# A change to a kernel

A Trainium2 kernel in Tile for eight cores. Each change is traced through the code before it is run; then its result is given, and at the end why.

## The inputs

From the reference program:

~~~python
D_MODEL = 2048
BATCH = 1
SEQ = 512
DEPTH = 1
HEAD_DIM = 128
ATTN_HEADS = 8
ATTN_KV_HEADS = 2
ATTN_WIDTH = ATTN_HEADS * HEAD_DIM
KV_WIDTH = ATTN_KV_HEADS * HEAD_DIM
DN_HEADS = 8
DN_KEY_DIM = 128
DN_VAL_DIM = 128
DN_KEY_WIDTH = DN_HEADS * DN_KEY_DIM
DN_VAL_WIDTH = DN_HEADS * DN_VAL_DIM
MIX_WIDTH = ATTN_WIDTH + DN_VAL_WIDTH
N_DIR = 2
DN_QKV_WIDTH = 2 * DN_KEY_WIDTH + DN_VAL_WIDTH
IN_WIDTH = ATTN_WIDTH + 2 * KV_WIDTH + DN_QKV_WIDTH + DN_VAL_WIDTH + 2 * N_DIR * DN_HEADS
SHORT_CONV = 3
FFN_CONV = 3
D_FF = 5632
GRID_W = 64
ROPE_THETA = 10000.0
Q_BLOCK = 128
DN_CHUNK = 64
NORM_EPS = 1e-6
N_MOD = 6
kernel_name = "hymba_axial_gqa_gated_deltanet_convffn_adaln"
_drawn_inputs = setup_float32
def setup_float32(seed: int = 0) -> dict:
    key = jax.random.key(0)
    ks = jax.random.split(key, 17)
    f32 = jnp.float32
    nrm = lambda k_, shape, s: jax.random.normal(k_, shape, f32) * s
    x = jax.random.normal(ks[0], (BATCH, SEQ, D_MODEL), f32)
    c = jax.random.normal(ks[1], (BATCH, D_MODEL), f32)
    w_ada = nrm(ks[2], (DEPTH, D_MODEL, N_MOD * D_MODEL), D_MODEL ** -0.5)
    b_ada = nrm(ks[3], (DEPTH, N_MOD * D_MODEL), 0.02)
    w_in = nrm(ks[4], (DEPTH, D_MODEL, IN_WIDTH), D_MODEL ** -0.5)
    attn_q_norm = 1.0 + nrm(ks[5], (DEPTH, HEAD_DIM), 0.02)
    attn_k_norm = 1.0 + nrm(ks[6], (DEPTH, HEAD_DIM), 0.02)
    dn_conv_w = nrm(ks[7], (DEPTH, SHORT_CONV, DN_QKV_WIDTH), SHORT_CONV ** -0.5)
    dn_A_log = jnp.log(jax.random.uniform(ks[8], (DEPTH, N_DIR, DN_HEADS), f32, 1.0, 16.0))
    dt = jnp.exp(jax.random.uniform(ks[9], (DEPTH, N_DIR, DN_HEADS), f32,
                                    float(np.log(1e-3)), float(np.log(1e-1))))
    dn_dt_bias = dt + jnp.log(-jnp.expm1(-dt))
    dn_norm_w = 1.0 + nrm(ks[10], (DEPTH, DN_VAL_DIM), 0.02)
    w_out = nrm(ks[11], (DEPTH, MIX_WIDTH, D_MODEL), MIX_WIDTH ** -0.5)
    w_up = nrm(ks[12], (DEPTH, D_MODEL, 2 * D_FF), D_MODEL ** -0.5)
    w_ffn_conv = nrm(ks[13], (DEPTH, FFN_CONV, 2 * D_FF), FFN_CONV ** -0.5)
    b_ffn_conv = nrm(ks[14], (DEPTH, 2 * D_FF), 0.02)
    w_down = nrm(ks[15], (DEPTH, D_FF, D_MODEL), D_FF ** -0.5)
    final_norm = 1.0 + nrm(ks[16], (D_MODEL,), 0.02)
    return {"x": x, "c": c, "w_ada": w_ada, "b_ada": b_ada, "w_in": w_in,
            "attn_q_norm": attn_q_norm, "attn_k_norm": attn_k_norm, "dn_conv_w": dn_conv_w,
            "dn_A_log": dn_A_log, "dn_dt_bias": dn_dt_bias, "dn_norm_w": dn_norm_w,
            "w_out": w_out, "w_up": w_up, "w_ffn_conv": w_ffn_conv, "b_ffn_conv": b_ffn_conv,
            "w_down": w_down, "final_norm": final_norm}
def setup_float32(seed=0):
    import zlib
    import numpy as np
    out = dict(_drawn_inputs(seed))
    spreads = {}
    factors = {'attn_q_norm': 8.0,
     'attn_k_norm': 8.0,
     'dn_norm_w': 7.012,
     'b_ffn_conv': 4.912,
     'final_norm': 2.906}
    for name, (base, spread) in spreads.items():
        noise = np.random.default_rng([zlib.crc32(name.encode()), seed]).standard_normal(out[name].shape)
        drawn = base * np.exp(spread * noise) if base else spread * noise
        out[name] = __import__('jax').numpy.asarray(drawn.astype(out[name].dtype))
    for name, factor in factors.items():
        out[name] = (out[name] * factor).astype(out[name].dtype)
    return out
def setup_inputs():
    return {k: jnp.asarray(v).astype(jnp.bfloat16) for k, v in setup_float32(0).items()}
~~~

## The kernel

This version passes the check below.

~~~python
import math
import ml_dtypes
import numpy as np
import concourse.bass as bass
from concourse import mybir
AF = mybir.ActivationFunctionType
ALU = mybir.AluOpType
BF = mybir.dt.bfloat16
F32 = mybir.dt.float32
MUL, ADD, SUB, MAX, MIN = ALU.mult, ALU.add, ALU.subtract, ALU.max, ALU.min
P = 128
S = 512
D = 2048
KT = 16
EPS = 1e-6
HD = 128
FW = 704
AW = 1024
KVW = 256
HOFF = KT * 2 * 704 * 2
KB = 1024
UPSEG = ((0, 704, 0), (640, 704, 704), (0, 640, 768))
def upcol(i):
    return i * P if i < 5 else (768 + (i - 5) * P if i < 10 else 640)
def input_shard_spec():
    return {"w_down": (None, ("core_a", "core_b", "hbm"), None)}
def _consts():
    i = np.arange(P)
    k, j = i[:, None], i[None, :]
    blk = 16
    kb, jb = k // blk, j // blk
    c = {}
    c["ident"] = (k == j)
    c["ones"] = np.ones((P, P))
    c["cmF"] = (k > j)
    c["cmB"] = (k < j)
    c["triF"] = (k <= j)
    c["triB"] = (k >= j)
    c["negF"] = np.where(k > j, -30000.0, 0.0)
    c["negB"] = np.where(k < j, -30000.0, 0.0)
    c["bdF"] = (kb == jb) & (k < j)
    c["bdB"] = (kb == jb) & (k > j)
    c["obF"] = kb < jb
    c["obB"] = kb > jb
    rot = np.zeros((P, P))
    for base in (0, 64):
        for a in range(32):
            rot[base + 32 + a, base + a] = -1.0
            rot[base + a, base + 32 + a] = 1.0
    c["rot"] = rot
    c["bsum"] = (k % 16) == (j % 16)
    names = list(c)
    arr = np.concatenate([np.asarray(c[n], np.float32) for n in names], axis=1)
    pos = np.arange(S)
    inv = 10000.0 ** (-np.arange(0, 64, 2, dtype=np.float32) / 64.0)
    ar = (pos // 64).astype(np.float32)[:, None] * inv
    ac = (pos % 64).astype(np.float32)[:, None] * inv
    cosT = np.concatenate([np.cos(ar), np.cos(ar), np.cos(ac), np.cos(ac)], 1).T
    sinT = np.concatenate([np.sin(ar), np.sin(ar), np.sin(ac), np.sin(ac)], 1).T
    arr = np.concatenate([arr, cosT, sinT], axis=1)
    return names, arr.astype(ml_dtypes.bfloat16)
M2K = {"P1": "w1", "Q1": "x1", "OT": "x2", "G1": "x0", "N": "w0", "NT": "w1", "H1": "w2", "NT2": "w3", "N2": "w5",
       "HH": "x0", "zv": "x1", "nw": "x2", "qdec": "x3", "Aq": "x4", "kdec": "x5",
       "Q2": "x6", "P2": "x7", "Q4": "x8", "P4": "x9", "G2": "x10", "Q8": "x11", "G4": "x12", "G8": "x13",
       "EB1": "x8", "EQ1": "x9", "EOT": "x10", "H2": "x6", "NT4": "x7",
       "ET": "x14", "zk": "x15", "keg": "x16", "ktv": "x17"}
M2K = {k: (v[0], int(v[1:])) for k, v in M2K.items()}
WOFF = {"dk": 84, "dq": 88, "dv": 92, "av": 96, "ak": 100, "aq": 104, "dz": 108, "gt": 112}
SILU, LNEXP = "silu_and_others", "natural_log_exp_and_others"
def kernel(tc, ins, outs):
    nc = tc.nc
    ctx_pools = []
    def pool(name, bufs=1, psum=False):
        g = tc.psum_pool(name=name, bufs=bufs) if psum else tc.sbuf_pool(name=name, bufs=bufs)
        p = g.__enter__()
        ctx_pools.append(g)
        return p
    pid = nc.sync.partition_id()
    vpid = nc.vector.partition_id()
    cst = pool("cst")
    M = pool("M")
    wk = pool("wk")
    psA = pool("psA", 3, True)
    psB = pool("psB", 3, True)
    psH = pool("psH", 1, True)
    psO = pool("psO", 1, True)
    dn = pool("dn")
    PS = {"mm": psA, "t": psB, "h": psH, "o": psO}
    def mt_(name, shape, off, dt=BF):
        return M.tile(shape, dt, name=name, offset=int(off * KB))
    def mm(out, lhsT, rhs, start=True, stop=True):
        return nc.tensor.matmul(out, lhsT, rhs, start=start, stop=stop)
    NOSYNC = mybir.DependencyInfo(mybir.DependencyClass.NoSync, mybir.DependencyReason.DATA)
    table = {"cur": None, "pre": None, "since": []}
    def use_table(need):
        if table["cur"] == need:
            return
        p = nc.scalar.preload_act_table_set(need)
        for i in table["since"]:
            tc.add_manual_dep(p.ins, i.ins.name, NOSYNC, reason="act table order")
        if table["pre"] is not None:
            tc.add_manual_dep(p.ins, table["pre"].ins.name, NOSYNC, reason="act table order")
        table.update(cur=need, pre=p, since=[])
    def act(out, in_, f, **kw):
        need = {AF.Silu: SILU, AF.Exp: LNEXP, AF.Ln: LNEXP}.get(f)
        if need:
            use_table(need)
        i = nc.scalar.activation(out, in_, f, **kw)
        if need:
            tc.add_manual_dep(i.ins, table["pre"].ins.name, NOSYNC, reason="act table order")
            table["since"].append(i)
        return i
    def after(i, *prev):
        for p in prev:
            tc.add_manual_dep(i.ins, p.ins.name, NOSYNC, reason="queue order")
        return i
    def warm(n, rhs, tag, *prev):
        ps = bankf(tag)
        for _ in range(n):
            i = after(mm(ps[:], ident, rhs), *prev)
        return i
    wl = [None, None]
    lastld = [None]
    def load(out, in_):
        i = nc.sync.dma_start(out=out, in_=in_)
        if lastld[0] is not None:
            tc.add_manual_dep(i.ins, lastld[0].ins.name, NOSYNC, reason="load order")
        lastld[0] = i
        return i
    def bankf(tag="mm"):
        return PS[tag].tile([P, S], F32, name=tag, tag=tag)
    def bankh(tag="t"):
        return PS[tag].tile([P, 1024], BF, name=tag, tag=tag)
    V = nc.vector
    G = nc.gpsimd
    flip = [0]
    def evac(out, in_):
        flip[0] ^= 1
        if flip[0]:
            return V.tensor_copy(out, in_)
        return act(out, in_, AF.Copy)
    use_table(SILU)
    names, arr = _consts()
    NCONST = arr.shape[1]
    cdram = nc.inline_tensor(arr, name="kconsts")
    ctile = cst.tile([P, len(names) * P], BF, name="ctile")
    C = {n: ctile[:, i * P:(i + 1) * P] for i, n in enumerate(names)}
    o0 = len(names) * P
    o1 = o0
    rope = mt_("rope", [P, 2 * S], 74)
    cosT, sinT = rope[:, 0:S], rope[:, S:2 * S]
    identt = cst.tile([P, P], BF, name="identt")
    ident = identt[:]
    bs16 = C["bsum"][:, 0:16]
    GRP = [list(range(8))]
    modr = cst.tile([32, P], F32, name="modr")
    mod2r = cst.tile([64, P], F32, name="mod2r")
    kvall = mt_("kvall", [P, 8, 2 * P], 76)
    x_in = ins["x"]
    crow = cst.tile([KT, P], BF, name="crow")
    load(crow[:], ins["c"][0].rearrange("(k p) -> k p", p=P))
    nc.scalar.dma_start(out=identt[:], in_=cdram[:, 0:P])
    badaR = cst.tile([6, 256], BF, name="badaR")
    xt = mt_("xt", [P, 4, D], 121)
    for t in range(3):
        load(xt[:, t, :], x_in[0, t * P:(t + 1) * P, :])
        if t == 0:
            load(badaR[:], ins["b_ada"][0].rearrange("(j r c) -> j r c", j=6, r=8)[:, bass.ds(pid, 1), :].squeeze(1))
    wada_v = ins["w_ada"][0].rearrange("(k p) (j r c) -> p k j r c", p=P, j=6, r=8)
    ada_t = {}
    def load_ada(j, off):
        ada_t[j] = mt_(f"ada{j}", [P, KT, 256], off)
        load(ada_t[j][:], wada_v[:, :, j, bass.ds(pid, 1), :].squeeze(2))
    load_ada(1, 137)
    load_ada(0, 145)
    load(xt[:, 3, :], x_in[0, 3 * P:4 * P, :])
    win = ins["w_in"][0].rearrange("(k p) c -> p k c", p=P)
    QKV0 = AW + 2 * KVW
    Z0 = QKV0 + 3072
    G0 = Z0 + 1024
    wq = {}
    def load_w(name, base, idx, n=P, after=None):
        t = mt_("w_" + name, [P, KT, n], WOFF[name])
        if after is not None:
            V.tensor_copy(t[0:1, 0, 0:1], after)
        load(t[:], win[:, :, bass.ds(idx * n + base, n)] if idx is not None else win[:, :, base:base + n])
        wq[name] = t
    load_w("gt", G0, None, 32)
    rowsT = cst.tile([P, P], BF, name="rowsT")
    V.memset(rowsT[:], 0.0)
    load(rowsT[0:9, :], ins["dn_conv_w"][0].rearrange("t (a h c) -> (t a) h c", a=3, h=8)[:, bass.ds(pid, 1), :].squeeze(1))
    load(rowsT[9:10, :], ins["attn_q_norm"][0:1, :])
    load(rowsT[10:11, :], ins["attn_k_norm"][0:1, :])
    dtb = cst.tile([P, 16], BF, name="dtb")
    load(dtb[:], ins["dn_dt_bias"].rearrange("a b c -> a (b c)").to_broadcast([P, 16]))
    alog = cst.tile([P, 16], BF, name="alog")
    load(alog[:], ins["dn_A_log"].rearrange("a b c -> a (b c)").to_broadcast([P, 16]))
    identf = cst.tile([P, P], F32, name="identf")
    V.tensor_copy(identf[:], ident)
    cc_g = tc.collective(replica_groups=GRP, shared_outs=[modr[:], kvall[:], mod2r[:]], sems=3)
    cc = cc_g.__enter__()
    def allgather(cc, dst, src, pat, sem, acq):
        inc = cc.remote_dma_broadcast_einops(dst, src, remote_sem=sem, repeat=pat)
        cc.wait_inc(sem, inc, acquire=[acq])
    def alltoall(cc, dst, src, pat, sem, acq):
        inc = cc.remote_dma_broadcast_einops(dst, src, remote_sem=sem, rearrange=pat)
        cc.wait_inc(sem, inc, acquire=[acq])
    pt = bankh()
    nc.tensor.transpose(pt[:, 0:KT], crow[:], ident[0:KT, 0:KT])
    cT = cst.tile([P, KT], BF, name="cT")
    act(cT[:], pt[:, 0:KT], AF.Silu)
    use_table(LNEXP)
    def mod_send(js, nm, recv, sem, tag, *prev):
        n = len(js) * 2
        m = cst.tile([P, n], F32, name=nm)
        ps = PS[tag].tile([P, n], F32, name=tag, tag=tag)
        for a, j in enumerate(js):
            for t in range(2):
                for k in range(KT):
                    after(mm(ps[:, a * 2 + t:a * 2 + t + 1], ada_t[j][:, k, t * P:(t + 1) * P], cT[:, k:k + 1], k == 0, k == KT - 1), *prev)
        for a, j in enumerate(js):
            V.tensor_tensor(m[:, a * 2:a * 2 + 2], ps[:, a * 2:a * 2 + 2], bview[:, j, :], ADD)
        ps = PS[tag].tile([n, P], F32, name=tag, tag=tag)
        last = nc.tensor.transpose(ps[:], m[:], identf[:])
        mt = cst.tile([n, P], F32, name=nm + "t")
        V.tensor_copy(mt[:], ps[:])
        allgather(cc, recv[:], mt[:], "R f p -> S (R f) p", sem, recv[:])
        return mt, last
    def mod_recv(n, recv, tag):
        ps = PS[tag].tile([P, 8, n], F32, name=tag, tag=tag)
        wl[0] = nc.tensor.transpose(ps[:].rearrange("p r f -> p (r f)"), recv[:], identf[0:8 * n, 0:8 * n])
        return ps
    ss = cst.tile([P, 8], F32, name="ss")
    rx = cst.tile([P, 4], F32, name="rx")
    hn1 = mt_("hn1", [P, KT, S], 0)
    HX = 1152
    def x_norm(t):
        junk = mt_("junk", [P, D], 24)
        act(junk[:, 0:HX], xt[:, t, 0:HX], AF.Square, accum_out=ss[:, 2 * t:2 * t + 1])
        junk2 = mt_("junk2", [P, D], 32)
        V.scalar_tensor_tensor(junk2[:, HX:D], xt[:, t, HX:D], 1.0, xt[:, t, HX:D], MUL, MUL, accum_out=ss[:, 2 * t + 1:2 * t + 2])
        V.tensor_tensor(rx[:, t:t + 1], ss[:, 2 * t:2 * t + 1], ss[:, 2 * t + 1:2 * t + 2], ADD)
        act(rx[:, t:t + 1], rx[:, t:t + 1], AF.Ln, scale=1.0 / D, bias=epsc(nc, cst, EPS))
        act(rx[:, t:t + 1], rx[:, t:t + 1], AF.Exp, scale=-0.5)
        i = V.tensor_scalar(xt[:, t, :], xt[:, t, :], rx[:, t:t + 1], None, MUL)
        if t == 3:
            after(i, shi)
        for k2 in range(2):
            pt = bankh("mm")
            for u in range(8):
                k = k2 * 8 + u
                i = nc.tensor.transpose(pt[:, u * P:(u + 1) * P], xt[:, t, k * P:(k + 1) * P], ident)
                after(i, w3 if t == 3 else w0)
            wl[1:] = [i]
            if t < 3:
                evac(hn1[:, k2 * 8:k2 * 8 + 8, t * P:(t + 1) * P], pt[:].rearrange("p (u c) -> p u c", u=8))
            else:
                for u in range(8):
                    k = k2 * 8 + u
                    o = hn1[:, k, t * P:(t + 1) * P]
                    if u % 5 in (1, 3):
                        act(o, pt[:, u * P:(u + 1) * P], AF.Identity, scale=sc1[:, k:k + 1], bias=sh1[:, k:k + 1])
                    else:
                        V.tensor_scalar(o, pt[:, u * P:(u + 1) * P], sc1[:, k:k + 1], sh1[:, k:k + 1], MUL, ADD)
    w0 = warm(12, xt[:, 0, 0:S], "o")
    for t in range(3):
        x_norm(t)
    pt = bankh()
    nc.tensor.transpose(pt[:, 0:6], badaR[:, 0:128], ident[0:6, 0:6])
    nc.tensor.transpose(pt[:, 6:12], badaR[:, 128:256], ident[0:6, 0:6])
    badaT = cst.tile([P, 12], F32, name="badaT")
    V.tensor_copy(badaT[:], pt[:, 0:12])
    bview = badaT[:].rearrange("p (t j) -> p j t", t=2)
    mod1t, mlast = mod_send([1, 0], "mod1", modr, cc.sems[0], "h")
    hold = mod1t[0:1, 0:1]
    load_w("dk", QKV0 + 1024, pid, after=hold)
    load(ctile[:], cdram[:, 0:o1])
    load_w("dq", QKV0, pid)
    load_w("dv", QKV0 + 2048, pid)
    kvh = pid // 4
    load_w("ak", AW, kvh)
    load_w("av", AW + KVW, kvh)
    ropek = mt_("ropek", [P, 2 * P], 30)
    load(ropek[:, 0:P], cdram[:, bass.ds((pid % 4) * P + o1, P)])
    load(ropek[:, P:2 * P], cdram[:, bass.ds((pid % 4) * P + o1 + S, P)])
    load(rope[:], cdram[:, o1:o1 + 2 * S])
    load_w("aq", 0, pid)
    load_w("dz", Z0, pid)
    nwb = cst.tile([P, P], BF, name="nwb")
    load(nwb[:], ins["dn_norm_w"][0:1, :].to_broadcast([P, P]))
    load_ada(2, 60)
    wout = mt_("wout", [P, 2, D], 113)
    load(wout[:], ins["w_out"][0].rearrange("(u r p) c -> p u r c", u=2, r=8)[:, :, bass.ds(pid, 1), :].squeeze(2))
    xown = mt_("xown", [64, D], 80)
    xv = x_in[0].rearrange("(t r q) c -> t r q c", t=4, r=8)
    for t in range(4):
        load(xown[t * 16:(t + 1) * 16, :], xv[t, bass.ds(pid, 1), :, :].squeeze(0))
    load_ada(4, 36)
    load_ada(3, 44)
    load_ada(5, 52)
    modp = mod_recv(4, modr, "h")
    sc1 = cst.tile([P, KT], F32, name="sc1")
    sh1 = cst.tile([P, KT], F32, name="sh1")
    V.tensor_scalar(sc1[:].rearrange("p (r t) -> p r t", t=2), modp[:, :, 0:2], 1.0, None, ADD)
    shi = V.tensor_copy(sh1[:].rearrange("p (r t) -> p r t", t=2), modp[:, :, 2:4])
    warm(4, xt[:, 0, 0:S], "o", mlast)
    for k in range(KT):
        o = hn1[:, k, 0:3 * P]
        if k % 3 == 1:
            act(o, o, AF.Identity, scale=sc1[:, k:k + 1], bias=sh1[:, k:k + 1])
        else:
            V.tensor_scalar(o, o, sc1[:, k:k + 1], sh1[:, k:k + 1], MUL, ADD)
    w3 = warm(5, xt[:, 0, 0:S], "o", wl[0])
    x_norm(3)
    warm(5, xt[:, 0, 0:S], "o", wl[1])
    pt = bankh()
    nc.tensor.transpose(pt[:, 0:P], rowsT[:], ident)
    vec = cst.tile([P, 12], F32, name="vec")
    V.tensor_copy(vec[:], pt[:, 0:12])
    pj = {}
    def proj(n):
        pj[n] = bankf()
        for k in range(KT):
            mm(pj[n][:], wq[n][:, k, :], hn1[:, k, :], k == 0, k == KT - 1)
    def proj_tok(n, tag, *prev):
        pp = bankf(tag)
        for t in range(4):
            for k in range(KT):
                after(mm(pp[:, t * P:(t + 1) * P], hn1[:, k, t * P:(t + 1) * P], wq[n][:, k, :], k == 0, k == KT - 1), *prev)
        return pp
    pg = PS["h"].tile([P, 4, 32], F32, name="h", tag="h")
    for t in range(4):
        for k in range(KT):
            mm(pg[:, t, :], hn1[:, k, t * P:(t + 1) * P], wq["gt"][:, k, :], k == 0, k == KT - 1)
    proj("dk")
    y = mt_("gy", [P, 4, 32], 19, F32)
    V.tensor_scalar(y[:, :, 0:16], pg[:, :, 0:16], -1.0, None, MUL)
    V.tensor_tensor(y[:, :, 16:32], pg[:, :, 16:32], dtb[:].unsqueeze(1).to_broadcast([P, 4, 16]), ADD)
    ya = mt_("gya", [P, 4, 32], 19.5, F32)
    V.scalar_tensor_tensor(ya[:], y[:], -1.0, y[:], MUL, MAX)
    expA = dn.tile([P, 16], F32, name="expA")
    act(expA[:], alog[:], AF.Exp)
    act(ya[:], ya[:], AF.Exp, scale=-1.0)
    act(ya[:], ya[:], AF.Ln, bias=1.0)
    V.scalar_tensor_tensor(y[:], y[:], 0.0, ya[:], MAX, ADD)
    bg = mt_("bg", [P, 2, 4, 16], 20, F32)
    act(bg[:, 0], y[:, :, 0:16], AF.Exp, scale=-1.0)
    V.scalar_tensor_tensor(bg[:, 1], y[:, :, 16:32], -1.0, expA[:].unsqueeze(1).to_broadcast([P, 4, 16]), MUL, MUL)
    beta = dn.tile([P, 2, 4], F32, name="beta")
    gb = dn.tile([P, 2, 4], BF, name="gb")
    for d in range(2):
        V.tensor_copy(gb[:, d, :].unsqueeze(2), bg[:, 1, :, bass.ds(vpid + d * 8, 1)])
        V.tensor_copy(beta[:, d, :].unsqueeze(2), bg[:, 0, :, bass.ds(vpid + d * 8, 1)])
    gbf = dn.tile([P, 2, 4], F32, name="gbf")
    V.tensor_copy(gbf[:], gb[:])
    def conv_silu(a, n):
        cdg = mt_("cdg", [P, 3, P], {"dk": 22.5, "dq": 23.25, "dv": 32}[n])
        for i in range(3):
            after(V.tensor_scalar(cdg[:, i, :], ident, vec[:, i * 3 + a:i * 3 + a + 1], None, MUL), shi)
        xc = wk.tile([P, S], BF, name="xc", tag="xg", bufs=2)
        if n == "dk":
            V.tensor_copy(xc[:], pj[n][:])
        else:
            act(xc[:], pj[n][:], AF.Copy)
        pc_ = bankf()
        mm(pc_[:], cdg[:, 1, :], xc[:], True, False)
        mm(pc_[:, 1:S], cdg[:, 0, :], xc[:, 0:S - 1], False, False)
        mm(pc_[:, 0:S - 1], cdg[:, 2, :], xc[:, 1:S], False, True)
        o = mt_("sl_" + n, [P, S], 16 + a)
        act(o[:], pc_[:], AF.Silu)
        return o
    def l2n(src, name, off, cadd, tag="t"):
        sq = wk.tile([P, S], BF, name="sq", tag="sq", bufs=2)
        V.tensor_tensor(sq[:], src[:], src[:], MUL)
        pn = bankf(tag)
        mm(pn[:], C["ones"], sq[:])
        rr = wk.tile([P, S], F32, name="rr", tag="ctmp", bufs=3)
        act(rr[:], pn[:], AF.Ln, bias=epsc(nc, cst, EPS))
        rb = wk.tile([P, S], BF, name="rb", tag="rb", bufs=2)
        act(rb[:], rr[:], AF.Exp, scale=-0.5, bias=epsc(nc, cst, cadd))
        o = mt_(name, [P, S], off)
        wl[0] = V.tensor_tensor(o[:], src[:], rb[:], MUL)
        return o
    def m2k(nm):
        where, slot = M2K[nm]
        return mt_(nm, [P, 2, 4, P], {"w": 84, "x": 121}[where] + slot * 2)
    DIRS = ("F", "B")
    OTHER = ("B", "F")
    slk = conv_silu(1, "dk")
    kn = l2n(slk, "kn", 28, 0.0)
    kni = wl[0]
    pc = PS["h"].tile([P, 16], F32, name="h", tag="h")
    mm(pc[:, 0:4], C["triF"], gb[:, 0, :])
    mm(pc[:, 4:8], C["triB"], gb[:, 1, :])
    mm(pc[:, 8:16], C["ones"], gb[:].rearrange("p d n -> p (d n)"))
    gct = dn.tile([P, 16], F32, name="gct")
    V.tensor_copy(gct[:], pc[:])
    dif = dn.tile([P, 8], F32, name="dif")
    V.tensor_tensor(dif[:], gct[:, 8:16], gct[:, 0:8], SUB)
    egc = dn.tile([P, 24], F32, name="egc")
    act(egc[:, 0:16], gct[:], AF.Exp)
    act(egc[:, 16:24], dif[:], AF.Exp)
    ET = m2k("ET")
    egr = []
    for d in range(2):
        tg = mt_("tg", [P, 4, P], 133 + 2 * d)
        for n in range(4):
            V.tensor_scalar(tg[:, n, :], C["tri" + DIRS[d]], gbf[:, d, n:n + 1], None, MUL)
        tgf = tg[:].rearrange("p n c -> p (n c)")
        pe = bankf("t")
        mm(pe[:], C["cm" + DIRS[d]], tgf, True, False)
        mm(pe[:].rearrange("p (n c) -> p n c", n=4), ident, C["neg" + DIRS[d]].unsqueeze(1).to_broadcast([P, 4, P]), False, True)
        act(ET[:, d].rearrange("p n c -> p (n c)"), pe[:], AF.Exp)
        pe = bankf("o")
        mm(pe[:], C["ones"], tgf)
        e = mt_(f"egr{d}", [P, S], 20.5 + d)
        act(e[:], pe[:], AF.Exp)
        egr.append(e)
    EB1, EQ1, EOT = m2k("EB1"), m2k("EQ1"), m2k("EOT")
    ETb = m2k("G8")
    for d in range(2):
        for n in range(4):
            V.tensor_scalar(ETb[:, d, n, :], ET[:, d, n, :], beta[:, d, n:n + 1], None, MUL)
    pt = bankh("h")
    for d in range(2):
        for n in range(4):
            o = (d * 4 + n) * P
            nc.tensor.transpose(pt[:, o:o + P], ETb[:, d, n, :], ident)
    ptv = pt[:].rearrange("p (d n c) -> p d n c", d=2, n=4)
    for d in range(2):
        bdm = C["bd" + DIRS[d]].unsqueeze(1).to_broadcast([P, 4, P])
        bdt = C["bd" + OTHER[d]].unsqueeze(1).to_broadcast([P, 4, P])
        G.tensor_tensor(EB1[:, d], ETb[:, d], bdm, MUL)
        V.tensor_tensor(EQ1[:, d], ptv[:, d], bdt, MUL)
    kk = bankf("t")
    for n in range(4):
        c = slice(n * P, (n + 1) * P)
        mm(kk[:, c], kn[:, c], kn[:, c])
    kkb = wk.tile([P, S], BF, name="kkb", tag="xg", bufs=2)
    act(kkb[:], kk[:], AF.Copy)
    kk4 = kkb[:].rearrange("p (n c) -> p n c", n=4)
    P1, Q1, OT, G1 = m2k("P1"), m2k("Q1"), m2k("OT"), m2k("G1")
    idb = ident.unsqueeze(1).to_broadcast([P, 4, P])
    for d in range(2):
        V.tensor_tensor(Q1[:, d], kk4, EQ1[:, d], MUL)
        V.tensor_tensor(P1[:, d], kk4, EB1[:, d], MUL)
    for d in range(2):
        obt = C["ob" + OTHER[d]].unsqueeze(1).to_broadcast([P, 4, P])
        V.tensor_tensor(EOT[:, d], ptv[:, d], obt, MUL)
    for d in range(2):
        V.tensor_tensor(G1[:, d], idb, P1[:, d], SUB)
        V.tensor_tensor(OT[:, d], kk4, EOT[:, d], MUL)
    def prod(dst, L, Rr, add=None):
        for d in range(2):
            ps = bankf("t")
            if add is not None and d == 1:
                mm(ps[:], ident, add[:, d].rearrange("p n c -> p (n c)"), True, False)
            for n in range(4):
                mm(ps[:, n * P:(n + 1) * P], L[:, d, n, :], Rr(n) if callable(Rr) else Rr[:, d, n, :], add is None or d == 0, (n == 3) if add is not None and d == 1 else True)
            o = dst[:, d].rearrange("p n c -> p (n c)")
            if d == 0 and add is not None:
                V.tensor_tensor(o, ps[:], add[:, d].rearrange("p n c -> p (n c)"), ADD)
            elif d == 0:
                V.tensor_copy(o, ps[:])
            else:
                act(o, ps[:], AF.Copy)
        return dst
    ktv = mt_("ktv", [P, 8, P], 155)
    keg, kdec = m2k("keg"), m2k("kdec")
    Q2 = prod(m2k("Q2"), P1, Q1)
    P2 = prod(m2k("P2"), Q1, P1)
    pt = bankh("h")
    for n in range(4):
        nc.tensor.transpose(pt[:, n * P:(n + 1) * P], kn[:, n * P:(n + 1) * P], ident)
    V.tensor_copy(ktv[:, 0:4, :].rearrange("p n c -> p (n c)"), pt[:, 0:S])
    for d in range(2):
        for n in range(4):
            V.tensor_scalar(keg[:, d, n, :], ktv[:, n, :], egc[:, d * 4 + n:d * 4 + n + 1], None, MUL)
            G.tensor_scalar(kdec[:, d, n, :], ktv[:, n, :], egc[:, 16 + d * 4 + n:16 + d * 4 + n + 1], None, MUL)
    Q4 = prod(m2k("Q4"), P2, Q2)
    P4 = prod(m2k("P4"), Q2, P2)
    G2 = prod(m2k("G2"), Q2, G1, add=G1)
    Q8 = prod(m2k("Q8"), P4, Q4)
    G4 = prod(m2k("G4"), Q4, G2, add=G2)
    G8 = prod(m2k("G8"), Q8, G4, add=G4)
    NN = prod(m2k("N"), OT, G8)
    NT = prod(m2k("NT"), G8, OT)
    H1 = m2k("H1")
    for d in range(2):
        V.tensor_tensor(H1[:, d], idb, NN[:, d], SUB)
    NT2 = prod(m2k("NT2"), NN, NT)
    N2 = prod(m2k("N2"), NT, NN)
    H2 = prod(m2k("H2"), NT2, H1, add=H1)
    NT4 = prod(m2k("NT4"), N2, NT2)
    HH = prod(m2k("HH"), NT4, H2, add=H2)
    proj("dq")
    proj("dv")
    slq = conv_silu(0, "dq")
    slv = conv_silu(2, "dv")
    qn = l2n(slq, "qn", 33, math.log(128 ** -0.5), "h")
    pt = bankh("h")
    for n in range(4):
        nc.tensor.transpose(pt[:, n * P:(n + 1) * P], slv[:, n * P:(n + 1) * P], ident)
    V.tensor_copy(ktv[:, 4:8, :].rearrange("p n c -> p (n c)"), pt[:, 0:S])
    qk = bankf("h")
    for n in range(4):
        c = slice(n * P, (n + 1) * P)
        mm(qk[:, c], kn[:, c], qn[:, c])
    Aq = m2k("Aq")
    qdec = m2k("qdec")[:].rearrange("p d n c -> p d (n c)")
    for d in range(2):
        V.tensor_tensor(Aq[:, d].rearrange("p n c -> p (n c)"), qk[:], ET[:, d].rearrange("p n c -> p (n c)"), MUL)
        G.tensor_tensor(qdec[:, d], qn[:], egr[d][:], MUL)
    def norm_rope(pp, n, gi, cos, sin, out, *prev):
        sq = wk.tile([P, S], BF, name="sq", tag="sq", bufs=2)
        act(sq[:, 0:n], pp, AF.Square)
        xg = wk.tile([P, S], BF, name="xg", tag="xg", bufs=2)
        V.tensor_scalar(xg[:, 0:n], pp, vec[:, gi:gi + 1], None, MUL)
        pn = bankf()
        mm(pn[:, 0:n], C["ones"], sq[:, 0:n])
        rr = wk.tile([P, S], F32, name="rr", tag="ctmp", bufs=3)
        act(rr[:, 0:n], pn[:, 0:n], AF.Ln, scale=1.0 / HD, bias=epsc(nc, cst, EPS))
        rb = wk.tile([P, S], BF, name="rb", tag="rb", bufs=2)
        act(rb[:, 0:n], rr[:, 0:n], AF.Exp, scale=-0.5)
        pr = bankf()
        mm(pr[:, 0:n], C["rot"], xg[:, 0:n])
        t1 = wk.tile([P, S], BF, name="t1", tag="t1", bufs=2)
        V.tensor_tensor(t1[:, 0:n], pr[:, 0:n], sin, MUL)
        t2 = wk.tile([P, S], BF, name="t2", tag="rb", bufs=2)
        G.tensor_tensor(t2[:, 0:n], xg[:, 0:n], cos, MUL)
        V.tensor_tensor(t1[:, 0:n], t1[:, 0:n], t2[:, 0:n], ADD)
        after(V.tensor_tensor(out, t1[:, 0:n], rb[:, 0:n], MUL), *prev)
    hn1q = mt_("hn1q", [P, KT, P], 24)
    after(V.tensor_copy(hn1q[:], hn1[:, :, bass.ds((vpid % 4) * P, P)]), kni)
    pkv = PS["mm"].tile([P, 2 * P], F32, name="mm", tag="mm")
    for k in range(KT):
        mm(pkv[:, 0:P], wq["ak"][:, k, :], hn1q[:, k, :], k == 0, k == KT - 1)
    for k in range(KT):
        mm(pkv[:, P:2 * P], hn1q[:, k, :], wq["av"][:, k, :], k == 0, k == KT - 1)
    kvs = cst.tile([P, 2 * P], BF, name="kvs")
    act(kvs[:, P:2 * P], pkv[:, P:2 * P], AF.Copy)
    norm_rope(pkv[:, 0:P], P, 10, ropek[:, 0:P], ropek[:, P:2 * P], kvs[:, 0:P])
    allgather(cc, kvall[:], kvs[:], "R p f -> S p R f", cc.sems[1], kvall[:])
    zv = prod(m2k("zv"), G8, lambda n: ktv[:, 4 + n, :])
    zk = prod(m2k("zk"), G8, keg)
    nw = m2k("nw")
    for d in range(2):
        ps = bankf("t")
        for n in range(4):
            mm(ps[:, n * P:(n + 1) * P], zk[:, d, n, :], HH[:, d, n, :])
        o = nw[:, d].rearrange("p n c -> p (n c)")
        if d == 0:
            V.tensor_scalar(o, ps[:], -1.0, None, MUL)
        else:
            act(o, ps[:], AF.Copy, scale=-1.0)
    ro = {n: mt_("ro_" + n, [P, S], o) for n, o in (("ak", 68), ("aq", 69))}
    av = dn.tile([P, 4, P], BF, name="av")
    cpk = V.tensor_copy(ro["ak"][:].rearrange("p (r c) -> p r c", r=4), kvall[:, bass.ds((vpid // 4) * 4, 4), 0:P])
    cpv = V.tensor_copy(av[:], kvall[:, bass.ds((vpid // 4) * 4, 4), P:2 * P])
    oF = bankf("o")
    st = [None, None]
    stb = [None, None]
    for step in range(4):
        for d in range(2):
            n = step if d == 0 else 3 - step
            c = slice(n * P, (n + 1) * P)
            pv = PS["t"].tile([P, P], F32, name="t", tag="t")
            mm(pv[:], HH[:, d, n, :], zv[:, d, n, :], True, step == 0)
            if step > 0:
                mm(pv[:], nw[:, d, n, :], stb[d][:], False, True)
            vn = dn.tile([P, P], BF, name="vn", tag=f"vn{d}", bufs=2)
            vi = V.tensor_scalar(vn[:], pv[:], beta[:, d, n:n + 1], None, MUL)
            if step < 3:
                pss = PS["t"].tile([P, P], F32, name="t", tag="t")
                mm(pss[:], kdec[:, d, n, :], vn[:])
                nst = dn.tile([P, P], F32, name="st", tag=f"st{d}", bufs=2)
                nsb = dn.tile([P, P], BF, name="stb", tag=f"stb{d}", bufs=2)
                if step == 0:
                    V.tensor_copy(nsb[:], pss[:])
                    act(nst[:], pss[:], AF.Copy)
                else:
                    gl = egc[:, 8 + d * 4 + n:8 + d * 4 + n + 1]
                    V.scalar_tensor_tensor(nsb[:], st[d][:], gl, pss[:], MUL, ADD)
                    if step < 2:
                        V.scalar_tensor_tensor(nst[:], st[d][:], gl, pss[:], MUL, ADD)
            if step > 0:
                mm(oF[:, c], qdec[:, d, c], stb[d][:], False, False)
            mm(oF[:, c], Aq[:, d, n, :], vn[:], step == 0 and d == 0, step == 3 and d == 1)
            if step < 3:
                st[d], stb[d] = nst, nsb
    wu_v = ins["w_up"][0].rearrange("(k p) (u r c) -> p k u r c", p=P, u=2, r=8)
    KA = 7
    wupA = mt_("wupA", [P, KA, 2 * FW], 16)
    V.tensor_copy(wupA[0:1, 0, 0:1], kvs[0:1, 0:1])
    for lo, hi, o in UPSEG:
        load(wupA[:, :, o:o + hi - lo], wu_v[:, 0:KA, 0 if o == 0 else 1, bass.ds(pid, 1), lo:hi].squeeze(2))
    ffR = cst.tile([4, 2 * FW], BF, name="ffR")
    wfc = ins["w_ffn_conv"][0].rearrange("t (u r c) -> t u r c", u=2, r=8)
    bfc = ins["b_ffn_conv"].rearrange("o (u r c) -> o u r c", u=2, r=8)
    for lo, hi, o in UPSEG:
        u = 0 if o == 0 else 1
        load(ffR[0:3, o:o + hi - lo], wfc[:, u, bass.ds(pid, 1), lo:hi].squeeze(1))
        load(ffR[3:4, o:o + hi - lo], bfc[:, u, bass.ds(pid, 1), lo:hi].squeeze(1))
    fnb = cst.tile([P, 256], BF, name="fnb")
    fnv = ins["final_norm"].rearrange("(e o c) -> e o c", e=8, o=1)
    for e in range(8):
        load(fnb[e * 16:(e + 1) * 16, :], fnv[e].to_broadcast([16, 256]))
    proj("aq")
    norm_rope(pj["aq"][:], S, 9, cosT, sinT, ro["aq"][:], cpk, cpv)
    pz = proj_tok("dz", "h")
    Pm = mt_("Pm", [P, 4, S], 70)
    mx = dn.tile([P, 4], F32, name="mx")
    sm = dn.tile([P, 4], F32, name="sm")
    scl = HD ** -0.5
    sc = []
    for t in range(4):
        ps = bankf("t" if t == 3 else "mm")
        sci = mm(ps[:], ro["aq"][:, t * P:(t + 1) * P], ro["ak"][:])
        sc.append(sci)
        mxi = V.reduce_max(mx[:, t:t + 1], ps[:], axis=mybir.AxisListType.X)
        V.tensor_scalar(mx[:, t:t + 1], mx[:, t:t + 1], -scl, None, MUL)
        act(Pm[:, t, :], ps[:], AF.Exp, scale=scl, bias=mx[:, t:t + 1], accum_out=sm[:, t:t + 1])
        V.reciprocal(sm[:, t:t + 1], sm[:, t:t + 1])
        V.tensor_scalar(Pm[:, t, :], Pm[:, t, :], sm[:, t:t + 1], None, MUL)
    zc = wk.tile([P, S], F32, name="zc", tag="ctmp", bufs=3)
    after(V.tensor_scalar(zc[:], pz[:], -40.0, None, MAX), mxi)
    zs = dn.tile([P, 4, P], BF, name="zs")
    after(V.tensor_tensor(zs[:], pz[:].rearrange("p (t c) -> p t c", t=4), nwb[:].unsqueeze(1).to_broadcast([P, 4, P]), MUL), mxi)
    act(zc[:], zc[:], AF.Exp, scale=-1.0)
    act(zc[:], zc[:], AF.Ln, bias=1.0)
    zg = wk.tile([P, S], BF, name="zg", tag="rb", bufs=2)
    act(zg[:], zc[:], AF.Exp, scale=-1.0)
    V.tensor_tensor(zs[:].rearrange("p t c -> p (t c)"), zs[:].rearrange("p t c -> p (t c)"), zg[:], MUL)
    mod2t, ml = mod_send([2, 4, 3, 5], "mod2", mod2r, cc.sems[2], "t", sc[3])
    wp = warm(5, hn1[:, 0, :], "h", ml)
    cc_g.__exit__(None, None, None)
    so = dn.tile([P, 4], F32, name="so")
    for t in range(4):
        sq = wk.tile([P, P], BF, name="sqo", tag="sqo", bufs=2)
        act(sq[:], oF[:, t * P:(t + 1) * P], AF.Square, accum_out=so[:, t:t + 1])
    act(so[:], so[:], AF.Ln, scale=1.0 / HD, bias=epsc(nc, cst, EPS))
    act(so[:], so[:], AF.Exp, scale=-0.5)
    mod2p = mod_recv(8, mod2r, "t")
    m2 = cst.tile([P, 4, KT], F32, name="m2")
    V.tensor_copy(m2[:].rearrange("p a (r t) -> p a r t", t=2), mod2p[:].rearrange("p r (a t) -> p a r t", a=4))
    V.tensor_scalar(m2[:, 1, :], m2[:, 1, :], 1.0, None, ADD)
    gt1, sc2, sh2, gt2 = [m2[:, a, :] for a in range(4)]
    def row_bcast(dst, col, tag, after):
        for q in range(4):
            ps = bankf(tag)
            for u in range(4):
                m = q * 4 + u
                b_ = mm(ps[:, u * P:(u + 1) * P], col[:, m:m + 1].to_broadcast([P, P]), ident)
                tc.add_manual_dep(b_.ins, after.ins.name, NOSYNC, reason="after the exchanges")
            act(dst[:, q * S:(q + 1) * S], ps[:], AF.Copy)
    PT = mt_("PT", [P, 4, S], 74)
    for k2 in range(2):
        pt = bankh("mm")
        for u in range(2):
            kb = k2 * 2 + u
            for t in range(4):
                after(nc.tensor.transpose(pt[:, u * S + t * P:u * S + (t + 1) * P], Pm[:, t, kb * P:(kb + 1) * P], ident), wp)
        evac(PT[:, k2 * 2:k2 * 2 + 2, :].rearrange("p a b -> p (a b)"), pt[:])
    po = bankf()
    for kb in range(4):
        pvi = mm(po[:], av[:, kb, :], PT[:, kb, :], kb == 0, kb == 3)
    mixT = [cst.tile([P, S], BF, name=f"mixT{i}") for i in range(2)]
    m0i = V.tensor_copy(mixT[0][:], po[:])
    mixo = dn.tile([P, 4, P], BF, name="mixo")
    pt = bankh("t")
    for t in range(4):
        V.scalar_tensor_tensor(mixo[:, t, :], oF[:, t * P:(t + 1) * P], so[:, t:t + 1], zs[:, t, :], MUL, MUL)
        nc.tensor.transpose(pt[:, t * P:(t + 1) * P], mixo[:, t, :], ident)
    V.tensor_copy(mixT[1][:], pt[:, 0:S])
    hT = cst.tile([P, KT, 64], F32, name="hT")
    pt = bankh("h")
    for m in range(KT):
        after(nc.tensor.transpose(pt[:, m * 64:(m + 1) * 64], xown[:, m * P:(m + 1) * P], ident[0:64, 0:64]), pvi)
    act(hT[:].rearrange("p m t -> p (m t)"), pt[:], AF.Copy)
    ffc = cst.tile([P, 11, 4], F32, name="ffc")
    pt = PS["mm"].tile([P, 11, 4], BF, name="mm", tag="mm")
    for i in range(11):
        nc.tensor.transpose(pt[:, i, :], ffR[:, upcol(i):upcol(i) + P], ident[0:4, 0:4])
    V.tensor_copy(ffc[:], pt[:])
    wupB = mt_("wupB", [P, KT - KA, 2 * FW], 16 + KA * 2.75)
    V.tensor_copy(wupB[0:1, 0, 0:1], mod2t[0:1, 0:1])
    def load_wupB(seg):
        for lo, hi, o in seg:
            load(wupB[:, :, o:o + hi - lo], wu_v[:, KA:KT, 0 if o == 0 else 1, bass.ds(pid, 1), lo:hi].squeeze(2))
    load_wupB(UPSEG[:2])
    finO = [mt_(f"finO{t}", [P, D], 84 + 4 * t) for t in range(4)]
    hnr = mt_("hnr", [P, 4, 8, KT, 16], 0)
    with tc.collective(replica_groups=GRP, shared_outs=[*[f[:] for f in finO], hnr[:]], sems=8) as cc:
        lastev = [None]
        def out_tile(t):
            dpo = mt_("dpoO", [P, D], 60 + 4 * t)
            for q in range(4):
                ps = bankf(("mm", "t")[q % 2])
                for i in range(2):
                    mm(ps[:], mixT[i][:, t * P:(t + 1) * P], wout[:, i, q * S:(q + 1) * S], i == 0, i == 1)
                lastev[0] = evac(dpo[:, q * S:(q + 1) * S], ps[:])
            alltoall(cc, finO[t][:], dpo[:], "R (S q) c -> S (R q) c", cc.sems[t], finO[t][:])
        def out_reduce(t):
            ph = PS["mm"].tile([P, KT, 16], F32, name="mm", tag="mm")
            for m in range(KT):
                i0 = mm(ph[:, m, :], finO[t][:, m * P:(m + 1) * P], bs16)
            hv = hT[:, :, t * 16:(t + 1) * 16]
            hg = mt_("hg", [P, KT, 16], 141 + t, F32)
            V.tensor_tensor(hg[:], ph[:], gt1.unsqueeze(2).to_broadcast([P, KT, 16]), MUL)
            i3 = V.tensor_tensor(hv, hv, hg[:], ADD)
            hsq = mt_("hsq", [P, KT, 16], 133 + t)
            hs = mt_("hs", [P, KT, 16], 137 + t, F32)
            i1 = act(hsq[:], hv, AF.Square)
            (V if t < 2 else G).tensor_tensor(hs[:], hv, sc2.unsqueeze(2).to_broadcast([P, KT, 16]), MUL)
            return hsq, hs, (i0, i1, i3)
        def norm2(t, hsq, hs, own, nxt):
            pn = PS["h"].tile([P, 16], F32, name="h", tag="h")
            for m in range(KT):
                after(mm(pn[:], C["ones"], hsq[:, m, :], m == 0, m == KT - 1), nxt[0])
            rh = wk.tile([P, 16], F32, name="rh", tag="rh", bufs=2)
            act(rh[:], pn[:], AF.Ln, scale=1.0 / D, bias=epsc(nc, cst, EPS))
            act(rh[:], rh[:], AF.Exp, scale=-0.5)
            after(V.tensor_tensor(hs[:], hs[:], rh[:].unsqueeze(1).to_broadcast([P, KT, 16]), MUL), nxt[2])
            hn2 = mt_("hn2", [P, KT, 16], 82 + 0.5 * t)
            V.tensor_tensor(hn2[:], hs[:], sh2.unsqueeze(2).to_broadcast([P, KT, 16]), ADD)
            allgather(cc, hnr[:, t].rearrange("p r k q -> p r (k q)"), hn2[:].rearrange("p k q -> p (k q)"), "R p f -> S p R f", cc.sems[4 + t], hnr[:, t])
            return hn2
        for t in range(4):
            out_tile(t)
        r = [out_reduce(0), out_reduce(1)]
        norm2(0, *r[0], r[1][2])
        r.append(out_reduce(2))
        norm2(1, *r[1], r[2][2])
        r.append(out_reduce(3))
        norm2(2, *r[2], r[3][2])
        hn2l = norm2(3, *r[3], r[3][2])
    V.tensor_copy(wupB[0:1, 0, 768:769], hn2l[0:1, 0, 0:1])
    load_wupB(UPSEG[2:])
    wdn = mt_("wdn", [P, 6, D], 60)
    load(wdn[:, 0:5, :], ins["w_down"][0][0:640, :].rearrange("(k p) c -> p k c", p=P))
    load(wdn[0:64, 5, :], ins["w_down"][0][640:704, :])
    G.memset(wdn[64:128, 5, :], 0.0)
    hb = mt_("hb", [P, 4, 2, 8, 16], 127)
    hT5 = hT[:].rearrange("p (e m) (t q) -> p t m e q", e=8, t=4)
    sel = cst.tile([P, 8, P], BF, name="sel")
    gT = mt_("gT", [P, 6, S], 121)
    G.memset(gT[64:128, 5, :], 0.0)
    tagc = [0]
    TAGS = ("mm", "mm", "mm", "t", "t", "t", "o", "h")
    def nbank():
        tg_ = TAGS[tagc[0] % 8]
        tagc[0] += 1
        return bankf(tg_)
    def up_k(ps, i, k):
        o = ps[:].rearrange("p (t r q) -> p t r q", t=4, r=8)
        w = wupA[:, k] if k < KA else wupB[:, k - KA]
        mm(o, w[:, upcol(i):upcol(i) + P], hnr[:, :, :, k, :], k == 0, k == KT - 1)
    def conv_tile(ps, i):
        w = [ffc[:, i, a:a + 1] for a in range(4)]
        tmp = wk.tile([P, S], F32, name="ctmp", tag="ctmp", bufs=3)
        act(tmp[:], ps[:], AF.Identity, scale=w[1], bias=w[3])
        V.scalar_tensor_tensor(tmp[:, 1:S], ps[:, 0:S - 1], w[0], tmp[:, 1:S], MUL, ADD)
        V.scalar_tensor_tensor(tmp[:, 0:S - 1], ps[:, 1:S], w[2], tmp[:, 0:S - 1], MUL, ADD)
        return tmp
    ups = {}
    first = (0, 1, 2, 3)
    for i in first:
        ups[i] = bankf("o" if i == 3 else "t")
    for t in range(4):
        for i in first:
            for k in range(KT):
                w = wupA[:, k] if k < KA else wupB[:, k - KA]
                fm = mm(ups[i][:, t * P:(t + 1) * P].rearrange("p (r q) -> p r q", r=8), w[:, upcol(i):upcol(i) + P], hnr[:, t, :, k, :], k == 0 and t == 0, k == KT - 1 and t == 3)
    for t in range(4):
        hc = G.tensor_copy(hb[:, t], hT5[:, t])
        tc.add_manual_dep(hc.ins, fm.ins.name, NOSYNC, reason="after the exchanges")
    G.memset(sel[:], 0.0)
    for e in range(8):
        G.tensor_copy(sel[:, e, e * 16:(e + 1) * 16], bs16)
    gt2h = cst.tile([P, KT], BF, name="gt2h")
    V.tensor_copy(gt2h[:], gt2)
    gt2b = cst.tile([P, D], BF, name="gt2b")
    row_bcast(gt2b, gt2h, "h", fm)
    def up_tile(i):
        if i not in ups:
            ups[i] = nbank()
            for k in range(KT):
                up_k(ups[i], i, k)
        return ups[i]
    for i in (0, 1, 2, 3, 10, 4):
        tg_ = conv_tile(up_tile(i), i)
        if i == 10:
            act(gT[0:64, 5, :], tg_[0:64, :], AF.Silu)
            V.tensor_tensor(gT[0:64, 5, :], gT[0:64, 5, :], tg_[64:128, :], MUL)
        else:
            act(gT[:, i, :], tg_[:], AF.Silu)
    for i in range(5):
        tv_ = conv_tile(up_tile(5 + i), 5 + i)
        V.tensor_tensor(gT[:, i, :], gT[:, i, :], tv_[:], MUL)
    use_table(LNEXP)
    for k in (0, 5, 1, 2, 3, 4):
        V.tensor_tensor(wdn[:, k, :], wdn[:, k, :], gt2b[:], MUL)
    fin = [mt_(f"fin{t}", [P, D], 96 + 4 * t) for t in range(4)]
    gat = [mt_(f"gat{t}", [P, 8, 256], (16, 32, 0, 141)[t]) for t in range(4)]
    with tc.collective(replica_groups=GRP, shared_outs=[*[f[:] for f in fin], *[g_[:] for g_ in gat]], sems=8) as cc:
        def down(t):
            dpo = mt_("dpo", [P, D], 133 + (t % 2) * 4)
            pss = [bankf(("mm", "t", "mm", "t")[q]) for q in range(4)]
            korder = (0, 5, 1, 2, 3, 4)
            for q in range(4):
                for j, k in enumerate(korder):
                    mm(pss[q][:], gT[:, k, t * P:(t + 1) * P], wdn[:, k, q * S:(q + 1) * S], j == 0, j == 5)
                evac(dpo[:, q * S:(q + 1) * S], pss[q][:])
            alltoall(cc, fin[t][:], dpo[:], "R (S q) c -> S (R q) c", cc.sems[t], fin[t][:])
        def finish(t):
            s1 = wk.tile([P, 1], F32, name="s1", tag="s1", bufs=2)
            htag = ("h", "o")[t % 2]
            pr = PS[htag].tile([P, 256], F32, name=htag, tag=htag)
            for m in range(2):
                mm(pr[:, m * P:(m + 1) * P], hb[:, t, m].rearrange("p e q -> p (e q)"), ident, m == 0, False)
            for e in range(8):
                mm(pr[:], sel[:, e, :], fin[t][:, e * 256:(e + 1) * 256], False, e == 7)
            jk = wk.tile([P, 256], BF, name="jk", tag="sq", bufs=2)
            act(jk[:], pr[:], AF.Square, accum_out=s1[:])
            sb = wk.tile([P, 2], BF, name="sb", tag="sb", bufs=2)
            V.tensor_copy(sb[:, 0:1], s1[:])
            V.tensor_tensor(sb[:, 1:2], s1[:], sb[:, 0:1], SUB)
            p1 = PS["t"].tile([P, 1], F32, name="t", tag="t")
            for u in range(2):
                mm(p1[:], C["bsum"], sb[:, u:u + 1], u == 0, u == 1)
            r1 = wk.tile([P, 1], F32, name="r1", tag="r1", bufs=2)
            act(r1[:], p1[:], AF.Ln, scale=1.0 / D, bias=epsc(nc, cst, EPS))
            act(r1[:], r1[:], AF.Exp, scale=-0.5)
            ob = mt_("ob", [P, 256], 129 + (t % 2) * 2)
            V.scalar_tensor_tensor(ob[:], pr[:], r1[:], fnb[:], MUL, MUL)
            return ob
        def gather(t, ob):
            gt = gat[t][:]
            allgather(cc, gt, ob[:], "R p f -> S p R f", cc.sems[4 + t], gt)
            ov = outs[0][0, t * P:(t + 1) * P, :].rearrange("(r q) (e c) -> e q r c", r=8, e=8)
            for e in range(8):
                eng = nc.sync if e % 2 == 0 else nc.scalar
                eng.dma_start(out=ov[e], in_=gat[t][e * 16:(e + 1) * 16])
        down(0)
        down(1)
        gather(0, finish(0))
        down(2)
        gather(1, finish(1))
        down(3)
        gather(2, finish(2))
        gather(3, finish(3))
    for g in reversed(ctx_pools):
        g.__exit__(None, None, None)
_EPS = {}
def epsc(nc, cst, val):
    key = (id(nc), val)
    if key not in _EPS:
        t = cst.tile([P, 1], F32, name=f"eps{len(_EPS)}")
        nc.vector.memset(t[:], val)
        _EPS[key] = t
    return _EPS[key][:]
~~~

## The check

Each version is built for the chip and then run in the instruction-level simulator with its race detector on. The run must end, and the outputs must be finite and agree with the reference within bounds. A version can fail by a data race, a semaphore race, a deadlock, NaN or inf, wrong values, a read of memory that it has not written, or a refusal by the build. The simulator fills memory that was never written with NaN and refuses most reads of bytes that still belong to an earlier tile. Tile gives a tile its slot at its first write; tiles of one tag take their slots in the order in which the code first writes them, while other ready work may be reordered; a deadlock over slots is found when the kernel is built.

## Change 1, to the kernel above

~~~diff
--- before.py
+++ after.py
@@ -49,6 +49,7 @@
             rot[base + a, base + 32 + a] = 1.0
     c["rot"] = rot
     c["bsum"] = (k % 16) == (j % 16)
+    c["b8"] = (k // 8) == (j // 8)
     names = list(c)
     arr = np.concatenate([np.asarray(c[n], np.float32) for n in names], axis=1)
     pos = np.arange(S)
@@ -602,9 +603,8 @@
         load(ffR[0:3, o:o + hi - lo], wfc[:, u, bass.ds(pid, 1), lo:hi].squeeze(1))
         load(ffR[3:4, o:o + hi - lo], bfc[:, u, bass.ds(pid, 1), lo:hi].squeeze(1))
     fnb = cst.tile([P, 256], BF, name="fnb")
-    fnv = ins["final_norm"].rearrange("(e o c) -> e o c", e=8, o=1)
-    for e in range(8):
-        load(fnb[e * 16:(e + 1) * 16, :], fnv[e].to_broadcast([16, 256]))
+    fnv = ins["final_norm"].rearrange("(o e c) -> o e c", o=1, e=8)
+    load(fnb[:].rearrange("(q e) c -> q e c", e=8), fnv.to_broadcast([16, 8, 256]))
     proj("aq")
     norm_rope(pj["aq"][:], S, 9, cosT, sinT, ro["aq"][:], cpk, cpv)
     pz = proj_tok("dz", "h")
@@ -740,8 +740,8 @@
     load(wdn[:, 0:5, :], ins["w_down"][0][0:640, :].rearrange("(k p) c -> p k c", p=P))
     load(wdn[0:64, 5, :], ins["w_down"][0][640:704, :])
     G.memset(wdn[64:128, 5, :], 0.0)
-    hb = mt_("hb", [P, 4, 2, 8, 16], 127)
-    hT5 = hT[:].rearrange("p (e m) (t q) -> p t m e q", e=8, t=4)
+    hb = mt_("hb", [P, 4, 2, 16, 8], 127)
+    hT5 = hT[:].rearrange("p (e m) (t q) -> p t m q e", e=8, t=4)
     sel = cst.tile([P, 8, P], BF, name="sel")
     gT = mt_("gT", [P, 6, S], 121)
     G.memset(gT[64:128, 5, :], 0.0)
@@ -776,7 +776,7 @@
         tc.add_manual_dep(hc.ins, fm.ins.name, NOSYNC, reason="after the exchanges")
     G.memset(sel[:], 0.0)
     for e in range(8):
-        G.tensor_copy(sel[:, e, e * 16:(e + 1) * 16], bs16)
+        G.tensor_copy(sel[:, e, :].rearrange("p (q e) -> p e q", e=8)[:, e, :], bs16)
     gt2h = cst.tile([P, KT], BF, name="gt2h")
     V.tensor_copy(gt2h[:], gt2)
     gt2b = cst.tile([P, D], BF, name="gt2b")
@@ -817,7 +817,7 @@
             htag = ("h", "o")[t % 2]
             pr = PS[htag].tile([P, 256], F32, name=htag, tag=htag)
             for m in range(2):
-                mm(pr[:, m * P:(m + 1) * P], hb[:, t, m].rearrange("p e q -> p (e q)"), ident, m == 0, False)
+                mm(pr[:, m * P:(m + 1) * P], hb[:, t, m].rearrange("p q e -> p (q e)"), ident, m == 0, False)
             for e in range(8):
                 mm(pr[:], sel[:, e, :], fin[t][:, e * 256:(e + 1) * 256], False, e == 7)
             jk = wk.tile([P, 256], BF, name="jk", tag="sq", bufs=2)
@@ -827,7 +827,7 @@
             V.tensor_tensor(sb[:, 1:2], s1[:], sb[:, 0:1], SUB)
             p1 = PS["t"].tile([P, 1], F32, name="t", tag="t")
             for u in range(2):
-                mm(p1[:], C["bsum"], sb[:, u:u + 1], u == 0, u == 1)
+                mm(p1[:], C["b8"], sb[:, u:u + 1], u == 0, u == 1)
             r1 = wk.tile([P, 1], F32, name="r1", tag="r1", bufs=2)
             act(r1[:], p1[:], AF.Ln, scale=1.0 / D, bias=epsc(nc, cst, EPS))
             act(r1[:], r1[:], AF.Exp, scale=-0.5)
@@ -837,10 +837,8 @@
         def gather(t, ob):
             gt = gat[t][:]
             allgather(cc, gt, ob[:], "R p f -> S p R f", cc.sems[4 + t], gt)
-            ov = outs[0][0, t * P:(t + 1) * P, :].rearrange("(r q) (e c) -> e q r c", r=8, e=8)
-            for e in range(8):
-                eng = nc.sync if e % 2 == 0 else nc.scalar
-                eng.dma_start(out=ov[e], in_=gat[t][e * 16:(e + 1) * 16])
+            ov = outs[0][0, t * P:(t + 1) * P, :].rearrange("(r q) (e c) -> (q e) r c", r=8, e=8)
+            nc.sync.dma_start(out=ov, in_=gt)
         down(0)
         down(1)
         gather(0, finish(0))
~~~

### Trace

1. The diff, hunk by hunk.
 - `_consts` gains `c["b8"]`, so `ctile` and `kconsts` widen by 128 columns.
 - The eight `fnb` loads become one, with `fnb` viewed as `(q e) c -> q e c`.
 - `hb` becomes `[P, 4, 2, 16, 8]`, and `hT5` ends in `q e`.
 - `sel` is written with a column step of 8.
 - The `pr` matmul reads `hb` as `p (q e)`.
 - The `p1` matmul uses `C["b8"]`.
 - `gather` sends one DMA on `nc.sync` in place of eight on two queues.

2. `b8` in the constants. Does a later column index shift wrongly? There are 14 names before and 15 after, with `b8` last, so `bsum` keeps columns 1664 to 1791 and `bs16` is unchanged. `o0 = len(names) * P` becomes 1920 and `o1 = o0`. The array concatenates cos and sin after the names, so the `rope` and `ropek` loads, based on `o1`, follow. `load(ctile[:], cdram[:, 0:o1])` writes 1920 columns, `b8` among them, long before `finish`.

3. Space grows by 256 bytes per partition. `M` ends at 157 KiB (`x17`: 121 + 34 + 2; `ktv`: 155 + 2), which is 160768 bytes.
 - `cst`: `ctile` 3840, `ffR` 2816, `hT` 4096, `gt2b` 4096, `sel` 2048, `mixT` 2048, and small tiles of about 6200, so about 25150.
 - `wk`: four tags of 2048, `ctmp` 6144, and small ones, so about 15200.
 - `dn`: about 7600.

 The sum is about 208700. The Trainium skill's SBUF page gives about 208 KiB usable, 212992 bytes. About 4200 bytes remain, so the extra 256 fit.

4. New order of the partitions in `finish`. The intended row is `q*8+e`.
 - Residual: `hT` is `[P, 16, 64]`. `"p (e m) (t q) -> p t m q e"` gives strides m 64, q 1, e 128 and shape `[P, 4, 2, 16, 8]`, equal to `hb`. The copy `hb[:, t]` from `hT5[:, t]` has three free dims, as before. Its size is 4·2·16·8·2 = 2048 bytes at 127 KiB, also unchanged, so it still ends at 129 where `ob` begins.
 - `hb[:, t, m]` as `p (q e)` is contiguous, 128 columns. The product with `ident` puts row `q*8+e`, column `p` into `pr[:, m*P:...]`, which is model column e·256 + m·128 + p. This agrees with k = 2e + m.

5. `sel`. `sel[:, e, :].rearrange("p (q e) -> p e q", e=8)[:, e, :]` has 16 columns, step 8, offset e. For e=0 the columns are 0, 8, ..., 120; for e=3 they are 3, 11, ..., 123; for e=7 they are 7, ..., 127. The source `bs16` is `[P, 16]` with ones where k%16 = q, so the shapes agree. The memset of the whole tile comes earlier on the same tile, and Tile orders the overlap. The matmul with `sel[:, e, :]` sums `fin` rows with k%16 = q into row `q*8+e`, columns e·256 onward. Other rows receive zero. The flags `m == 0` and `e == 7` are untouched, so the bank's accumulation runs as before.

6. `p1`. `b8[k, j]` is one when k//8 = j//8, so row `q*8+e` receives the sum over the eight e of one token q. It is symmetric, so lhsT needs no transpose. This is the token's sum of squares over 2048 columns, which `scale=1.0 / D` expects.

7. Output. `gat[t]` is `[P, 8, 256]`, with p = q·8+e and R the sending core. In `ov` q has stride 2048 and e has stride 256 with 8 values. Since 8·256 = 2048, `(q e)` is one dim of step 256 and count 128. Then r has stride 16·2048 and c has stride 1. The shape is `[128, 8, 256]`, equal to `gt`. Row `t*128 + r*16 + q` is the token core r holds. The SBUF side steps partitions in dim 0 only. There are 1024 runs of 512 bytes over 16 engines, far below 65,535. The removed scalar DMAs carried no waits of their own. The allgather's `acquire=[acq]` names `gat[t]`, and the DMA reads exactly it.

8. The `fnb` load: `load(fnb[:].rearrange("(q e) c -> q e c", e=8), fnv.to_broadcast([16, 8, 256]))`. Source: `"(o e c) -> o e c"` is `[1, 8, 256]`, broadcast to `[16, 8, 256]`. The shapes match, and the intent is `fnb[q*8+e] = final_norm[e*256:...]`, the right weight for the new rows.

 Is the destination pattern legal on the SBUF side? Its dims are [8 rows, 16], [1 row, 8], [1, 256], so the second dim steps a whole partition. The source's leading dim has step 0 and its second 256, so the two dims cannot be merged on both sides into one of 128. The Trainium skill's DMA page covers this shape: an SBUF-side pattern whose non-leading dim steps whole partitions builds and runs but mis-addresses, because the descriptor generator takes the partition from dim 0 and applies later steps inside that partition's row. The exemption is for a destination walked through a shape register. No such register appears here.

9. The consequence, with numbers. Dim 0 reaches partitions 0, 8, ..., 120. For q=0, e=0 partition 0 receives columns 0 to 255, which is right. For q=0, e=1 the address moves on by one row of `fnb`, 512 bytes, still in partition 0: past the end of `fnb`, in whatever `cst` holds next. For e=7 the offset is 3584 bytes. Partitions 1 to 7, 9 to 15 and so on get nothing.

 The first reader is `V.scalar_tensor_tensor(ob[:], pr[:], r1[:], fnb[:], MUL, MUL)` over all 128 partitions, so 112 rows would be read unwritten. No other line writes `fnb`; the eight removed loads were its only writers. They used plain slices `fnb[e * 16:(e + 1) * 16, :]`, with partitions in dim 0 alone.

10. Does something printed turn the view back into dim 0? `load` passes `out` straight to `nc.sync.dma_start`. No printed line splits it. Whether the simulator follows the chip's reading or flat indexing is not shown; under flat indexing all 128 rows would be written correctly, and steps 2 to 7 leave nothing else open.

11. Weighing. The reordering is consistent across `hb`, `sel`, `b8`, `ov` and the meaning of `fnb`, and space holds. The one fault is the `fnb` destination. By the rule of step 8 it lands outside its tile and leaves 112 partitions unwritten, which would be met as an out-of-bounds access at the load or as an unwritten read at `ob`. The forecast is a failure of memory access, with substantial doubt because a flat reading of the pattern would make the version pass.

Verdict before the run: it reads memory that it has not written, or goes out of bounds (chance of passing: 42 in 100).

### Result

The version read memory that it had not written, or went out of bounds.

~~~text
concourse.bass_interp.WorkerFailure: Worker process crashed during simulation: 1 (exit code 1), 2 (exit code 1), 3 (exit code 1), 4 (exit code 1), 5 (exit code 1), 6 (exit code 1), 7 (exit code 1), 8 (exit code 1)
Worker 1 raised ValueError: fnb_1197: access pattern [[2048, 16], [1, 2048]] at element offset 0, with 2-byte elements, spans bytes [0, 4096) of each partition, counted from the tensor's first byte there, but the tensor's bytes there are [0, 512). On trn2 a run past the end does not wrap into the next partition: it lands on whatever is allocated after the tensor in the same one. Keep the access inside the tensor, or allocate one tensor that covers the whole range
(The other workers' errors are in this exception's `raised`, and on stderr.)
~~~

## Trying a fix

Steps 8 and 9 found this fault: in the message for `fnb_1197`, step 2048 with count 16 is the view's eight-row `q` step, and [1, 2048] is `e` and `c` merged into one run of 4096 bytes, against the tensor's 512. A repair must name partitions in dim 0 alone.

~~~diff
--- before.py
+++ after.py
@@ -604,6 +604,7 @@
         load(ffR[3:4, o:o + hi - lo], bfc[:, u, bass.ds(pid, 1), lo:hi].squeeze(1))
     fnb = cst.tile([P, 256], BF, name="fnb")
-    fnv = ins["final_norm"].rearrange("(o e c) -> o e c", o=1, e=8)
-    load(fnb[:].rearrange("(q e) c -> q e c", e=8), fnv.to_broadcast([16, 8, 256]))
+    fnv = ins["final_norm"].rearrange("(e c) -> e c", e=8)
+    for q in range(16):
+        load(fnb[q * 8:(q + 1) * 8, :], fnv)
     proj("aq")
     norm_rope(pj["aq"][:], S, 9, cosT, sinT, ro["aq"][:], cpk, cpv)
~~~

Sixteen loads of `[8, 256]` write rows `q*8` to `q*8+7`, so 16 · 8 = 128 rows are covered once and row `q*8+e` holds columns from `e*256`. No tile grows; the load chain gains eight entries over the version before the change. The remaining risk is in what the early stop hid: the `ov` store, whose merged `(q e)` dim counts out, and the strided `sel` copies. Both look sound, so a pass is likely. Chance of passing: 90 in 100.

The patched version passed the check.

The run confirms that the plain slices of `fnb` satisfy the check and that the reordered rows and the merged `ov` store pass together; neither was tested alone, and the patched version was not run on a chip. The patch cures the fault. It gives up the single `fnb` load, issuing sixteen where the kernel before the change issued eight. Going back to the old row order would also mend it, but would undo the one-DMA output.

## Why change 1 failed

The deciding rule is the DMA page's: an SBUF-side access takes its partition from dim 0 only, and later steps run on inside that partition. The same fault would act on a chip (this kernel was not run there): the page measured on trn2 that a run past a tensor's end lands on the bytes allocated after it. The original loads were protected by plain slices, `fnb[e * 16:(e + 1) * 16, :]`.

The trace in hindsight. The forecast was right. Step 8 decided it, by finding that the destination moves to another partition in a later dim; step 9 followed that to the spill past `fnb`. Recounted: 14 names before the change, 160768 bytes for `M`, 2048 bytes for `hb`, 3584 as the offset for e=7, 112 unwritten rows, 1024 output runs. Step 9 traces e as a separate dim; the message prints it joined with c, over the same addresses. Step 10 left open whether the simulator reads the pattern flat; the message settles that it does not, and that the access itself is refused, before any read at `ob`. The patched version keeps the reordered `hb`, `sel`, `b8` and output, and its pass supports steps 4 to 7.

To carry over. When several SBUF loads are folded into one DMA through a rearranged tile view, write out the [step, count] pairs: if the dims after the first, counted from where the access starts, reach past the end of the tile's row, the data stays in the same partition and runs past the tile's end, unless the destination is walked through a shape register.
